# Rescheduling of the layer-1 sample score and transpose hooks inside the in1 projection

A Trainium2 kernel in Tile, reviewed for correctness before it was run.

## The reference

~~~python
import math
import jax, jax.numpy as jnp
from jax import lax
import numpy as np
D_MODEL = 1024
BATCH = 1
SEQ = 256
DEPTH = 2
DEC_BATCH = 8
DEC_SEQ = 1
PAST_LEN = 256
PAGE_SIZE = 128
HEAD_DIM = 64
MIX_WIDTH = D_MODEL
A_HEADS = (MIX_WIDTH // 2) // HEAD_DIM
A_WIDTH = A_HEADS * HEAD_DIM
B_WIDTH = MIX_WIDTH - A_WIDTH
B_GROUPS = 4
B_GROUP_DIM = B_WIDTH // B_GROUPS
CHUNK = 128
MOBA_BLOCK = 256
MOBA_TOPK = 3
ROPE_THETA = 500000.0
ROPE_DIMS = HEAD_DIM // 4
C_HEADS = (MIX_WIDTH // 2) // HEAD_DIM
C_WIDTH = C_HEADS * HEAD_DIM
D_WIDTH = MIX_WIDTH - C_WIDTH
POOL_WINDOWS = (2, 4, 8, 16)
POOL_GROUPS = len(POOL_WINDOWS)
POOL_GROUP_DIM = D_WIDTH // POOL_GROUPS
POOL_STATE = max(POOL_WINDOWS) - 1
Q_BLOCK = 128
D_FF = ((8 * D_MODEL // 3 + 255) // 256) * 256
CONV_W = 3
EPS = 1e-6
kernel_name = "moba_gmlp_stickbreaking_pool_convffn_step"
def rmsnorm(x, g):
    xf = x.astype(jnp.float32)
    y = xf * lax.rsqrt(jnp.mean(xf * xf, axis=-1, keepdims=True) + EPS)
    return (y * g).astype(x.dtype)
def layer_norm(x, g):
    xf = x.astype(jnp.float32)
    mu = jnp.mean(xf, axis=-1, keepdims=True)
    xc = xf - mu
    y = xc * lax.rsqrt(jnp.mean(xc * xc, axis=-1, keepdims=True) + EPS)
    return (y * g).astype(x.dtype)
def rope_partial(x, pos):
    half = ROPE_DIMS // 2
    inv_freq = ROPE_THETA ** (-(jnp.arange(half, dtype=jnp.float32) * 2.0 / ROPE_DIMS))
    ang = pos.astype(jnp.float32)[:, None] * inv_freq[None, :]
    cos = jnp.cos(ang)[None, :, None, :]
    sin = jnp.sin(ang)[None, :, None, :]
    xf = x.astype(jnp.float32)
    x1, x2, rest = xf[..., :half], xf[..., half:ROPE_DIMS], xf[..., ROPE_DIMS:]
    out = jnp.concatenate([x1 * cos - x2 * sin, x2 * cos + x1 * sin, rest], axis=-1)
    return out.astype(x.dtype)
def gather_pages(cache, page_table):
    g = cache[page_table]
    db, npg, pg = g.shape[0], g.shape[1], g.shape[2]
    return g.reshape(db, npg * pg, *g.shape[3:])
def moba_attention(q, k, v, q_pos):
    B, Tq, H, dh = q.shape
    L = k.shape[1]
    nb = -(-L // MOBA_BLOCK)
    pad = nb * MOBA_BLOCK - L
    kb = jnp.pad(k, ((0, 0), (0, pad), (0, 0), (0, 0))).reshape(B, nb, MOBA_BLOCK, H, dh)
    vb = jnp.pad(v, ((0, 0), (0, pad), (0, 0), (0, 0))).reshape(B, nb, MOBA_BLOCK, H, dh)
    kmean = jnp.mean(kb.astype(jnp.float32), axis=2)
    topk = min(MOBA_TOPK, nb)
    qb = Q_BLOCK if Tq % Q_BLOCK == 0 else Tq
    nqb = Tq // qb
    qs = q.reshape(B, nqb, qb, H, dh).transpose(0, 1, 3, 2, 4).reshape(B * nqb, H, qb, dh)
    ps = q_pos.reshape(nqb, qb)
    bidx = jnp.repeat(jnp.arange(B, dtype=jnp.int32), nqb)
    jidx = jnp.tile(jnp.arange(nqb, dtype=jnp.int32), B)
    scale = HEAD_DIM ** -0.5
    blk_off = jnp.arange(MOBA_BLOCK, dtype=jnp.int32)
    def one(args):
        qh, bi, ji = args
        pos = ps[ji]
        kbh = kb[bi].transpose(2, 0, 1, 3)
        vbh = vb[bi].transpose(2, 0, 1, 3)
        own = pos // MOBA_BLOCK
        gate = jnp.einsum('hqd,nhd->hqn', qh.astype(jnp.float32), kmean[bi])
        past = jnp.arange(nb)[None, None, :] < own[None, :, None]
        gate = jnp.where(past, gate, -jnp.inf)
        _, top = lax.top_k(gate, topk)
        top_ok = jnp.arange(topk)[None, None, :] < own[None, :, None]
        sel = jnp.concatenate([top, jnp.broadcast_to(own[None, :, None], (H, qb, 1))], axis=-1)
        ok = jnp.concatenate([jnp.broadcast_to(top_ok, (H, qb, topk)), jnp.ones((H, qb, 1), bool)], axis=-1)
        ks = jax.vmap(lambda kh, ih: kh[ih])(kbh, sel)
        vs = jax.vmap(lambda vh, ih: vh[ih])(vbh, sel)
        kpos = sel[..., None] * MOBA_BLOCK + blk_off
        mask = ok[..., None] & (kpos <= pos[None, :, None, None])
        s = jnp.einsum('hqd,hqjsd->hqjs', qh, ks).astype(jnp.float32) * scale
        s = jnp.where(mask, s, -jnp.inf)
        p = jax.nn.softmax(s.reshape(H, qb, -1), axis=-1).reshape(s.shape)
        return jnp.einsum('hqjs,hqjsd->qhd', p.astype(vs.dtype), vs)
    out = lax.map(one, (qs, bidx, jidx))
    return out.reshape(B, Tq, H, dh)
def stick_breaking_attention(q, k, v, q_pos):
    B, Tq, H, dh = q.shape
    L = k.shape[1]
    qb = Q_BLOCK if Tq % Q_BLOCK == 0 else Tq
    nqb = Tq // qb
    qs = q.reshape(B, nqb, qb, H, dh).transpose(1, 0, 2, 3, 4)
    ps = q_pos.reshape(nqb, qb)
    kpos = jnp.arange(L, dtype=jnp.int32)
    scale = HEAD_DIM ** -0.5
    def one(args):
        qh, pos = args
        z = jnp.einsum('bqhd,bkhd->bhqk', qh, k).astype(jnp.float32) * scale
        before = kpos[None, :] < pos[:, None]
        log_keep = jnp.where(before, jax.nn.log_sigmoid(-z), 0.0)
        later = lax.cumsum(log_keep, axis=3, reverse=True) - log_keep
        w = jnp.where(before, jnp.exp(jax.nn.log_sigmoid(z) + later), 0.0)
        return jnp.einsum('bhqk,bkhd->bqhd', w.astype(v.dtype), v)
    out = lax.map(one, (qs, ps))
    return out.transpose(1, 0, 2, 3, 4).reshape(B, Tq, H, dh)
def spatial_gating(u, v, sgu_w, sgu_b):
    B, T, _ = v.shape
    c = min(T, CHUNK)
    nc = T // c
    w = jnp.tril(sgu_w[:, :c, :c])
    vg = v.reshape(B, nc, c, B_GROUPS, B_GROUP_DIM)
    f = jnp.einsum('gts,bnsgd->bntgd', w, vg) + sgu_b[:, :c].T[None, None, :, :, None]
    return u * f.reshape(B, T, B_WIDTH)
def pool_mixer(u_prev, u_new, pos, pool_w, pool_scale):
    B, T, _ = u_new.shape
    P = u_prev.shape[1]
    u_all = jnp.concatenate([u_prev, u_new], axis=1).astype(jnp.float32)
    cs = jnp.pad(jnp.cumsum(u_all, axis=1), ((0, 0), (1, 0), (0, 0)))
    end = cs[:, P + 1:P + 1 + T]
    parts = []
    for g, w in enumerate(POOL_WINDOWS):
        sl = slice(g * POOL_GROUP_DIM, (g + 1) * POOL_GROUP_DIM)
        start = cs[:, P + 1 - w:P + 1 - w + T, sl]
        cnt = jnp.minimum(pos + 1, w).astype(jnp.float32)[None, :, None]
        parts.append((end[..., sl] - start) / cnt)
    pooled = jnp.concatenate(parts, axis=-1) - u_new.astype(jnp.float32)
    pooled = pooled.astype(u_new.dtype).reshape(B, T, POOL_GROUPS, POOL_GROUP_DIM)
    mixed = jnp.einsum('btgc,gcd->btgd', pooled, pool_w).reshape(B, T, D_WIDTH)
    return mixed * pool_scale
def moba_gmlp_mixer(x, pos, past_kv, norm_g, w_in, sgu_gain, sgu_w, sgu_b, w_out):
    B, T, _ = x.shape
    h = rmsnorm(x, norm_g)
    z = h @ w_in
    q, k, v, bu, bv = jnp.split(z, [A_WIDTH, 2 * A_WIDTH, 3 * A_WIDTH, 3 * A_WIDTH + B_WIDTH], axis=-1)
    q = rope_partial(q.reshape(B, T, A_HEADS, HEAD_DIM), pos)
    k = rope_partial(k.reshape(B, T, A_HEADS, HEAD_DIM), pos)
    v = v.reshape(B, T, A_HEADS, HEAD_DIM)
    new_kv = jnp.stack([k, v], axis=2)
    if past_kv is None:
        k_all, v_all = k, v
    else:
        k_all = jnp.concatenate([past_kv[:, :, 0], k], axis=1)
        v_all = jnp.concatenate([past_kv[:, :, 1], v], axis=1)
    a = moba_attention(q, k_all, v_all, pos).reshape(B, T, A_WIDTH)
    bvn = layer_norm(jax.nn.gelu(bv), sgu_gain)
    b_out = spatial_gating(jax.nn.gelu(bu), bvn, sgu_w, sgu_b)
    y = jnp.concatenate([a, b_out], axis=-1) @ w_out
    return x + y, new_kv, bvn
def sb_pool_mixer(x, pos, past_kv, pool_prev, norm_g, w_in, pool_w, pool_scale, w_out):
    B, T, _ = x.shape
    h = rmsnorm(x, norm_g)
    z = h @ w_in
    q, k, v, u = jnp.split(z, [C_WIDTH, 2 * C_WIDTH, 3 * C_WIDTH], axis=-1)
    q = q.reshape(B, T, C_HEADS, HEAD_DIM)
    k = k.reshape(B, T, C_HEADS, HEAD_DIM)
    v = v.reshape(B, T, C_HEADS, HEAD_DIM)
    new_kv = jnp.stack([k, v], axis=2)
    if past_kv is None:
        k_all, v_all = k, v
    else:
        k_all = jnp.concatenate([past_kv[:, :, 0], k], axis=1)
        v_all = jnp.concatenate([past_kv[:, :, 1], v], axis=1)
    c_out = stick_breaking_attention(q, k_all, v_all, pos).reshape(B, T, C_WIDTH)
    d_out = pool_mixer(pool_prev, u, pos, pool_w, pool_scale)
    new_pool = jnp.concatenate([pool_prev, u], axis=1)[:, -POOL_STATE:]
    y = jnp.concatenate([c_out, d_out], axis=-1) @ w_out
    return x + y, new_kv, new_pool
def conv_ffn(x, prev, norm_g, w_gate, w_up, conv_w, conv_b, w_down):
    T = x.shape[1]
    h = rmsnorm(x, norm_g)
    g = h @ w_gate
    g_all = jnp.concatenate([prev, g], axis=1)
    gc = sum(conv_w[i] * g_all[:, i:i + T] for i in range(CONV_W)) + conv_b
    a = jax.nn.gelu(gc) * (h @ w_up)
    return x + a @ w_down, g_all[:, -(CONV_W - 1):]
def setup_inputs(seed: int = 0) -> dict:
    key = jax.random.key(seed)
    ks = jax.random.split(key, 32)
    f32 = jnp.float32
    nrm = lambda k, shape, s: jax.random.normal(k, shape, f32) * s
    n_pages = PAST_LEN // PAGE_SIZE
    n_used = DEC_BATCH * n_pages
    n_phys = n_used + n_used // 4
    perm = jax.random.permutation(ks[0], n_phys)
    page_table = perm[:n_used].reshape(DEC_BATCH, n_pages).astype(jnp.int32)
    in0 = 3 * A_WIDTH + 2 * B_WIDTH
    in1 = 3 * C_WIDTH + D_WIDTH
    return {
        "x_prompt": nrm(ks[1], (BATCH, SEQ, D_MODEL), 1.0),
        "x_sample": nrm(ks[2], (DEC_BATCH, DEC_SEQ, D_MODEL), 1.0),
        "cache_l0_kv": nrm(ks[3], (n_phys, PAGE_SIZE, 2, A_HEADS, HEAD_DIM), 1.0),
        "cache_l1_kv": nrm(ks[4], (n_phys, PAGE_SIZE, 2, C_HEADS, HEAD_DIM), 1.0),
        "page_table": page_table,
        "state_l1_pool": nrm(ks[5], (DEC_BATCH, POOL_STATE, D_WIDTH), 1.0),
        "state_ffn_conv": nrm(ks[6], (DEPTH, DEC_BATCH, CONV_W - 1, D_FF), 1.0),
        "l0_norm": 1.0 + nrm(ks[7], (D_MODEL,), 0.02),
        "l0_w_in": nrm(ks[8], (D_MODEL, in0), D_MODEL ** -0.5),
        "l0_sgu_gain": 1.0 + nrm(ks[9], (B_WIDTH,), 0.02),
        "l0_sgu_w": nrm(ks[10], (B_GROUPS, CHUNK, CHUNK), CHUNK ** -0.5),
        "l0_sgu_b": 1.0 + nrm(ks[11], (B_GROUPS, CHUNK), 0.1),
        "l0_w_out": nrm(ks[12], (MIX_WIDTH, D_MODEL), MIX_WIDTH ** -0.5),
        "l1_norm": 1.0 + nrm(ks[13], (D_MODEL,), 0.02),
        "l1_w_in": nrm(ks[14], (D_MODEL, in1), D_MODEL ** -0.5),
        "l1_pool_w": nrm(ks[15], (POOL_GROUPS, POOL_GROUP_DIM, POOL_GROUP_DIM), POOL_GROUP_DIM ** -0.5),
        "l1_pool_scale": 1.0 + nrm(ks[16], (D_WIDTH,), 0.1),
        "l1_w_out": nrm(ks[17], (MIX_WIDTH, D_MODEL), MIX_WIDTH ** -0.5),
        "ffn_norm": 1.0 + nrm(ks[18], (DEPTH, D_MODEL), 0.02),
        "ffn_w_gate": nrm(ks[19], (DEPTH, D_MODEL, D_FF), D_MODEL ** -0.5),
        "ffn_w_up": nrm(ks[20], (DEPTH, D_MODEL, D_FF), D_MODEL ** -0.5),
        "ffn_conv_w": nrm(ks[21], (DEPTH, CONV_W, D_FF), CONV_W ** -0.5),
        "ffn_conv_b": nrm(ks[22], (DEPTH, D_FF), 0.02),
        "ffn_w_down": nrm(ks[23], (DEPTH, D_FF, D_MODEL), D_FF ** -0.5),
        "final_norm": 1.0 + nrm(ks[24], (D_MODEL,), 0.02),
    }
def reference(x_prompt, x_sample, cache_l0_kv, cache_l1_kv, page_table, state_l1_pool, state_ffn_conv,
              l0_norm, l0_w_in, l0_sgu_gain, l0_sgu_w, l0_sgu_b, l0_w_out,
              l1_norm, l1_w_in, l1_pool_w, l1_pool_scale, l1_w_out,
              ffn_norm, ffn_w_gate, ffn_w_up, ffn_conv_w, ffn_conv_b, ffn_w_down, final_norm):
    pos_p = jnp.arange(SEQ, dtype=jnp.int32)
    pos_s = PAST_LEN + jnp.arange(DEC_SEQ, dtype=jnp.int32)
    past0 = gather_pages(cache_l0_kv, page_table)
    past1 = gather_pages(cache_l1_kv, page_table)
    bp = x_prompt.shape[0]
    pool_zero = jnp.zeros((bp, POOL_STATE, D_WIDTH), x_prompt.dtype)
    conv_zero = jnp.zeros((bp, CONV_W - 1, D_FF), x_prompt.dtype)
    xp, xs = x_prompt, x_sample
    conv_p, conv_s = [], []
    for layer in range(DEPTH):
        if layer % 2 == 0:
            xp, kv0_p, _ = moba_gmlp_mixer(xp, pos_p, None, l0_norm, l0_w_in, l0_sgu_gain, l0_sgu_w, l0_sgu_b, l0_w_out)
            xs, kv0_s, sgu_v_s = moba_gmlp_mixer(xs, pos_s, past0, l0_norm, l0_w_in, l0_sgu_gain, l0_sgu_w, l0_sgu_b, l0_w_out)
        else:
            xp, kv1_p, pool_p = sb_pool_mixer(xp, pos_p, None, pool_zero, l1_norm, l1_w_in, l1_pool_w, l1_pool_scale, l1_w_out)
            xs, kv1_s, pool_s = sb_pool_mixer(xs, pos_s, past1, state_l1_pool, l1_norm, l1_w_in, l1_pool_w, l1_pool_scale, l1_w_out)
        xp, cp = conv_ffn(xp, conv_zero, ffn_norm[layer], ffn_w_gate[layer], ffn_w_up[layer], ffn_conv_w[layer], ffn_conv_b[layer], ffn_w_down[layer])
        xs, cs = conv_ffn(xs, state_ffn_conv[layer], ffn_norm[layer], ffn_w_gate[layer], ffn_w_up[layer], ffn_conv_w[layer], ffn_conv_b[layer], ffn_w_down[layer])
        conv_p.append(cp)
        conv_s.append(cs)
    y_prompt = rmsnorm(xp, final_norm)
    y_sample = rmsnorm(xs, final_norm)
    ffn_conv_p = jnp.stack(conv_p, axis=0)
    ffn_conv_s = jnp.stack(conv_s, axis=0)
    return (y_prompt, y_sample, kv0_p, kv0_s, sgu_v_s, kv1_p, kv1_s, pool_p, pool_s, ffn_conv_p, ffn_conv_s)
_drawn_inputs = setup_inputs
def setup_inputs(seed=0):
    import zlib
    import numpy as np
    out = dict(_drawn_inputs(seed))
    spreads = {}
    factors = {'l0_sgu_gain': 2.974, 'l1_norm': 2.681, 'ffn_conv_b': 4.341, 'final_norm': 2.851}
    for name, (base, spread) in spreads.items():
        noise = np.random.default_rng([zlib.crc32(name.encode()), seed]).standard_normal(out[name].shape)
        drawn = base * np.exp(spread * noise) if base else spread * noise
        out[name] = __import__('jax').numpy.asarray(drawn.astype(out[name].dtype))
    for name, factor in factors.items():
        out[name] = (out[name] * factor).astype(out[name].dtype)
    return out
~~~

## The kernel before

This version passed the check below.

Parts that the change does not touch are left out, as marked.

~~~python
from contextlib import ExitStack
import numpy as np
import concourse.bass as bass
import concourse.tile as tile
from concourse import mybir
from concourse._compat import with_exitstack
F32 = mybir.dt.float32
F32R = mybir.dt.float32r
BF16 = mybir.dt.bfloat16
I32 = mybir.dt.int32
AF = mybir.ActivationFunctionType
ALU = mybir.AluOpType
AX = mybir.AxisListType
PSUM = bass.MemoryType.PSUM
P = 128
D = 1024
KD = D // P
SEQ = 256
NS = 8
T = SEQ + NS
TP = 272
WP = 144
X0 = 7
W0 = 2
HD = 64
NH = 8
PAST = 256
PAGE = 128
NPG = PAST // PAGE
NPHYS = 20
DFF = 2816
NF = DFF // P
EPS = 1e-6
MMB = 4
KQ, MQ = 5, 6
WARM = 15
NEG = -1e30
SCALE = HD ** -0.5
POOLW = (2, 4, 8, 16)
NST = 15
# ... lines 41 to 67 left out
_PHASES = _phases()
_NB = sum(len(o) for _, o in _PHASES)
C8 = 6
_CHUNKS = [8] * C8 + [16] * ((_NB - 8 * C8) // 16)
assert sum(_CHUNKS) == _NB
_COLS = {"in0": {"q": 0, "k": 4, "v": 8, "bu": 12, "bv": 16}, "in1": {"q": 0, "k": 4, "v": 8, "u": 12}}
# ... lines 74 to 102 left out
_FIRST = [((0, 2), (0, 1)), ((2, 6), (1, 1)), ((6, 8), (1, 2)), ((8, 12), (2, 2)), ((12, 16), (2, 3)), ((16, 20), (3, 4)), ((20, 24), (4, 5)), ((0, 0), (5, 8))]
# ... lines 104 to 114 left out
_VEC = {}
# ... lines 116 to 122 left out
_NVEC = _vec_layout()
_CST = {}
def _consts():
# ... lines 126 to 137 left out
    C, S = np.ones((P, T), f), np.zeros((P, T), f)
# ... lines 139 to 143 left out
    _EDGE = np.zeros((P, 384), f)
    _EDGE[r[1:], r[1:]], _EDGE[r, 2 * P + r] = 1, 1
    _ROPE = np.ascontiguousarray(np.concatenate([C, S], 1))
# ... lines 147 to 153 left out
    add("icnt", np.concatenate([np.tile((f(1) / np.minimum(np.arange(16) + 1, w).astype(f))[None, :], (P, 1)) for w in POOLW], 1))
    return np.ascontiguousarray(np.concatenate(parts, 1))
_CST_ARR = _consts()
_INS = [
# ... lines 158 to 162 left out
_OUTS = [
# ... lines 164 to 168 left out
def tile_decoder_step(ctx: ExitStack, tc: tile.TileContext, a):
# ... lines 170 to 181 left out
    con = ctx.enter_context(tc.tile_pool(name="con", bufs=1))
    rawp = ctx.enter_context(tc.tile_pool(name="rawp", bufs=3))
    gap0 = ctx.enter_context(tc.tile_pool(name="gap0", bufs=1))
    wsh = ctx.enter_context(tc.tile_pool(name="wsh", bufs=4))
    gap1 = ctx.enter_context(tc.tile_pool(name="gap1", bufs=1))
    wsl = ctx.enter_context(tc.tile_pool(name="wsl", bufs=4))
    gap2 = ctx.enter_context(tc.tile_pool(name="gap2", bufs=1))
    up = ctx.enter_context(tc.tile_pool(name="up", bufs=24))
    pp = ctx.enter_context(tc.tile_pool(name="pp", bufs=5))
    sm = ctx.enter_context(tc.tile_pool(name="sm", bufs=3))
    drp = ctx.enter_context(tc.tile_pool(name="drp", bufs=1, space=bass.MemoryType.DRAM))
    psm = ctx.enter_context(tc.tile_pool(name="psm", bufs=MMB, space=PSUM))
    psa = ctx.enter_context(tc.tile_pool(name="psa", bufs=8 - MMB, space=PSUM))
    def f4(name, shape=(P, 4, T), dt=F32):
        return up.tile(list(shape), dt, tag="u", name=name)
# ... lines 197 to 200 left out
    def at(name):
        return psa.tile([P, 512], F32, tag="at", name=name)
    X = con.tile([P, KD, T], F32, name="X")
    VEC = con.tile([P, _NVEC], F32, name="VEC")
    CST = con.tile([P, _CST_ARR.shape[1]], F32, name="CST")
    PT = con.tile([1, NS * NPG], I32, name="PT")
    CSTATE = con.tile([P, 2, 2, NF, NS], F32, name="CSTATE")
    C0 = con.tile([P, 2, NF, NS], F32, name="C0")
    PALL = con.tile([P, 4, NS, 16], F32, name="PALL")
    def mmb(name):
        return psm.tile([P, 512], F32, tag="mm", name=name)
# ... lines 212 to 224 left out
    NT = _NB // 8
# ... lines 226 to 228 left out
    gap0.tile([P, 32], F32, name="gap0")
    gap1.tile([P, 48], F32, name="gap1")
    gap2.tile([P, 40], F32, name="gap2")
    def wtiles(tt):
        return [p.tile([P, 8, WP], F32R, tag=f"w{x}", name=f"w{x}{tt}")[:, :, W0:W0 + P] for p, x in ((wsh, "h"), (wsl, "l"))]
    def by_block(w):
        return w.rearrange("p (b c) -> p b c", c=P)
    def raw(ci):
        if ci not in raws:
            n = _CHUNKS[ci] * P
            r = f4(f"raw{ci}", (P, n)) if ci < C8 else rawp.tile([P, n], F32, tag="raw", name=f"raw{ci}")
# ... lines 240 to 243 left out
    LOOK = {19: 1, 21: 2, 105: 2, 106: 2, 107: 2, 108: 1, 109: 1, 110: 0, 111: 2}
    NEAR = (3, 5, 10, 12, 15, 16, 17, 18)
# ... lines 246 to 297 left out
    def run(order, rhs, evac, hooks=None, ahead=None):
# ... lines 299 to 303 left out
        for m, k in order:
# ... lines 305 to 308 left out
            if m not in ps:
                ps[m] = at(f"mm{i}") if i in spare else psm.tile([P, 512], F32, tag="mm", name=f"mm{i}")
                first = True
                if ahead and m[1] == KD - 2:
                    e = m[0], KD - 1
                    ps[e] = psm.tile([P, 512], F32, tag="mm", name=f"mm{i}_ahead")
# ... lines 315 to 345 left out
    CS = f4("ropecs", (P, 2, T))
# ... lines 347 to 365 left out
    GAIN = first[0][0]
# ... lines 367 to 374 left out
    ones = con.tile([P, P], F32, name="ones")
    g.memset(ones, 1.0)
    onesr = con.tile([P, P], F32R, name="onesr")
    epst = con.tile([P, 1], F32, name="epst")
# ... lines 379 to 386 left out
    class Norm:
        def __init__(self, name):
            self.name, self.acc = name, None
        def add(self, m):
            q = sm.tile([P, T], F32, tag="sq", name=f"sq_{self.name}{m}")
# ... lines 392 to 394 left out
            elif m == 1:
                n = sm.tile([P, T], F32, tag="acc", name=f"acc_{self.name}", bufs=2)
# ... lines 397 to 400 left out
        def split(self):
            self.hl = [sm.tile([P, T], F32R, tag=f"n{x}", name=f"n{x}_{self.name}", bufs=1) for x in "hl"]
# ... lines 403 to 405 left out
    def rstd_of(parts, scale, name, pin=False, bank=None, w=None):
# ... lines 407 to 411 left out
        R = sm.tile([P, T], F32, tag="R", name=f"R_{name}", bufs=2)
# ... lines 413 to 416 left out
    def behind(i, j):
        tc.add_manual_dep(i.ins, j.ins.name, mybir.DependencyInfo(mybir.DependencyClass.NoSync, mybir.DependencyReason.DATA), reason="order")
# ... lines 419 to 471 left out
    PZ = con.tile([P, NPG, NS, 32], F32, name="PZ")
# ... lines 473 to 486 left out
    class Turn:
# ... lines 488 to 494 left out
        def write(self):
            self.far = drp.tile([P, 1024], F32, tag=self.name, name=f"{self.name}_far")
# ... lines 497 to 515 left out
    def conv_prep(l):
        cw = vec("cw")
        w = lambda i: cw[:, (l * 3 + i) * NF:(l * 3 + i + 1) * NF].unsqueeze(2).to_broadcast([P, NF, NS])
        t = sm.tile([P, NF, NS], F32, tag="cprep", name=f"cprep{l}", bufs=1)
# ... lines 520 to 522 left out
    def ffn(l, xg, nrm, down_evac, hooks=None, ahead=None):
        cw, cb = vec("cw"), vec("cb")
        wc = lambda i, j: cw[:, (l * 3 + i) * NF + j:(l * 3 + i) * NF + j + 1]
        cvo = sm.tile([P, NF, 10], F32, tag="cvo", name=f"cvo{l}", bufs=1)
# ... lines 527 to 529 left out
        R = None
        nrm.split()
        def norm():
            nonlocal R
            R = nrm.finish()
            gelu_set()
        def evac(m, o):
            n, j = m
            if n == "g":
                wk = f4(f"wk{l}_{j}", (P, 2, T))
                C = wk[:, 0, :]
                G = wk[:, 1, :]
# ... lines 542 to 549 left out
            else:
                wk = half.pop(j)
                C, A = wk[:, 0, :], wk[:, 1, :]
# ... lines 553 to 579 left out
    def final():
# ... lines 581 to 584 left out
        sq = sm.tile([P, T], F32, tag="R", name="sq_last", bufs=2)
        L = KD - 1
# ... lines 587 to 601 left out
        def rest():
            acc = nrm.acc
            p = [mmb(f"ns_fin{b}") for b in range(2)]
            Y = [f4(f"y{i}", (P, w)) for i, w in enumerate((D, D + KD * NS))]
# ... lines 606 to 615 left out
            R = [sm.tile([P, w], F32, tag=f"Rf{b}", name=f"R_fin{b}", bufs=1) for b, w in enumerate((1, 1, NS))]
# ... lines 617 to 720 left out
    def norm0():
        R = rstd_of([sq0[1][:, 0, :]], 1.0 / D, "n0", True)
# ... lines 723 to 728 left out
    mask0 = con.tile([P, 384], F32, name="mask0")
# ... lines 730 to 737 left out
    def in0_evac(m, o):
# ... lines 739 to 742 left out
        if n in "qk":
            d = (q4 if n == "q" else k4)[:, t, :]
            z = pp.tile([P, T], F32, tag="p", name=f"rz_{n}{t}")
# ... lines 746 to 769 left out
    def s_soft(h, ps):
        st = sm.tile([P, 4], F32, tag="st", name=f"st0_{h}")
        pr = pp.tile([P, 384], F32, tag="p", name=f"p0_{h}")
# ... lines 773 to 811 left out
    def sm_soft():
        own = sm.tile([P, 4, 32], F32, tag="own", name="own", bufs=1)
# ... lines 814 to 820 left out
        st = sm.tile([P, 2], F32, tag="sts", name="sts", bufs=1)
        turned["most"] = v.tensor_reduce(st[:, 0:1], pS[:, :L1], AX.X, ALU.max, negate=True)
        behind(turned["most"], turned["bsq"])
        pr = pp.tile([P, L1], F32, tag="p", name="psamp")
# ... lines 825 to 827 left out
        ow = sm.tile([P, 4 * NS], F32, tag="ow", name="ow", bufs=1)
        v.tensor_scalar(ow, cst("sm"), pr[:, PAST:L1], None, ALU.mult)
        st0["ps"], st0["ow"] = pr, ow
    def sm_tr():
# ... lines 832 to 838 left out
        ob = sm.tile([P, 4, NS], F32, tag="ob", name="ob", bufs=1)
# ... lines 840 to 842 left out
    def sm_out():
        osam = sm.tile([P, 4, NS], F32, tag="osam", name="osam", bufs=1)
# ... lines 845 to 853 left out
    def sum4(e, t4, name):
        acc = sm.tile([P, T], F32, tag="acc", name=name, bufs=2)
# ... lines 856 to 860 left out
    def parts(x, name):
        h, l = [sm.tile([P, T], F32R, tag=f"n{e}", name=f"n{e}_{name}", bufs=1) for e in "hl"]
# ... lines 863 to 873 left out
    def gm_var():
# ... lines 875 to 877 left out
        mu = sm.tile([P, T], F32, tag="sq", name="mu")
# ... lines 879 to 884 left out
    def gm_norm():
# ... lines 886 to 888 left out
        bvn = sm.tile([P, 4, NS], F32, tag="bvn", name="bvn", bufs=1)
# ... lines 890 to 949 left out
    blk(123, s_own, 0)
    blk(123, gm_square)
    for h in range(4, 8):
        blk(136, s_squares, h)
    blk(133, v_squares, (0, 1))
    blk(136, v_squares, (2, 3))
    blk(140, s_own, 1)
    blk(96, sgu_load)
    blk(62, gm_mean)
    blk(120, gm_var)
    blk(124, sm_score)
    blk(124, sm_soft)
    blk(135, gm_norm)
    blk(137, gm_gelu)
    blk(143, sm_tr)
    blk(156, lambda: late(a["bvn"], st0["bvn"]))
    for t in range(4):
        blk((150, 150, 151, 152)[t], gm_tr, t)
    blk(152, gm_own)
    for t in range(4):
        blk((154, 154, 157, 157)[t], gm_gate, t)
    for t in range(3):
        blk((138, 145, 153)[t], gm_bu, t)
        blk((154, 154, 157)[t], gm_mul, t)
    run(orders["in0"], pick(xg), in0_evac, hk)
    hk = Hooks()
    for m in range(0, KD, 2):
        blk(2, late_x, m)
    blk(1, gm_bu, 3)
    blk(1, gm_mul, 3)
    blk(5, late, a["k0"], k4)
    blk(5, late, a["v0"], v4)
    blk(24, late, a["cs"], CSTATE[:, :, 1])
    for i in range(2):
        blk(8, sample_av_of(st0, PZ, vtiles, i, "l0"))
    for t in range(4):
        blk(8, s_av, t)
    blk(12, sm_out)
    blk(44, lnexp)
    late(CSTATE, a["cstate"].rearrange("p (l i j s) -> p l i j s", l=2, i=2, j=NF))
    for l in range(2):
        conv_prep(l)
    xg, nrm, evac = residual(vec("f0"), "f0")
    run(orders["out0"], pick([catA, catB]), evac, hk)
    norm_f = nrm
    xg1, nrm1, evac = residual(vec("n1"), "n1")
    ktiles, kload = page_list(a["kt1"], "K1")
    vtiles, vload = page_list(a["vp1"], "V1")
    hk = Hooks()
    for n in range(8):
        hk.at(n, drip_of(kload, 2))
    ffn(0, xg, norm_f, evac, hk)
    late(PALL, a["pstate"].rearrange("p (g s i) -> p g s i", g=4, s=NS))
    xg = xg1
    nrm1.split()
    q4, k4, v4 = f4("q4b"), f4("k4b"), f4("v4b")
    vt = f4("vt1", (P, 2, 512))
    catA, catB = [], []
    pw, pws = f4("pw", (P, 4, P)), f4("pws", (P, 2, 4, P), F32R)
    late(pw, a["poolw"].rearrange("p (g d) -> p g d", d=P))
    pwh, pwl = pws[:, 0], pws[:, 1]
    plp = sm.tile([P, 4, NST], F32, tag="plp", name="plp", bufs=1)
    icnt = cst("icnt").rearrange("p (g i) -> p g i", g=4)
    st1 = {}
    qz1 = sample_z("l1")
    R = None
    def norm1():
        nonlocal R
        R = nrm1.finish()
        sigmoid_set()
    edge = f4("edge", (P, 384))
    late(edge, a["edge"])
    keeps = [con.tile([P, 385], F32, name=f"keep{i}") for i in range(2)]
    for z in keeps:
        g.memset(z[:, P:P + 1], 0.0)
        g.memset(z[:, 384:385], 0.0)
    def stick(w, z, t):
        n, keep = 384, keeps[t % 2]
        for a0, a1 in ((1, P), (P + 1, n)):
            s.activation(keep[:, a0:a1], z[:, a0:a1], AF.Sigmoid, scale=-1.0)
        s.activation(w, z, AF.Sigmoid)
        v.tensor_tensor_scan(keep[:, 1:n][:, ::-1], keep[:, 1:n][:, ::-1], edge[:, 1:][:, ::-1], 0.0, ALU.mult, ALU.max)
        turned["z", t] = v.tensor_tensor(w, w, keep[:, 1:], ALU.mult)
    def stick_all(w, z):
        n = PAST
        keep = sm.tile([P, T], F32, tag="sq", name="keep_s")[:, :n]
        s.activation(keep, z, AF.Sigmoid, scale=-1.0)
        s.activation(w, z, AF.Sigmoid)
        v.tensor_tensor_scan(keep[:, ::-1], keep[:, ::-1], edge[:, P:P + 1].to_broadcast([P, n]), 1.0, ALU.mult, ALU.max)
        v.tensor_tensor(w[:, :n - 1], w[:, :n - 1], keep[:, 1:], ALU.mult)
    turn1 = [Turn("turn1a")]
    def z_qk(t):
        pss = [at(f"Z1_{2 * t + i}") for i in range(2)]
        hd = [(q4[b:b + 64, t, :], k4[b:b + 64, t, :]) for b in (0, 64)]
        for ps, (qh, kh) in zip(pss, hd):
            pe.matmul(ps[:, 0:P], qh[:, 0:P], kh[:, 0:P], start=True, stop=False, skip_group_check=True)
        for ps, (qh, kh) in zip(pss, hd):
            pe.matmul(ps[:, P:384], qh[:, P:SEQ], kh[:, 0:SEQ], start=False, stop=True, skip_group_check=True)
        for i, ps in enumerate(pss):
            w = st1["w", 2 * t + i] = pp.tile([P, 384], F32, tag="p", name=f"w1_{2 * t + i}")
            stick(w, ps[:, :384], 2 * t + i)
        if t == 2:
            turn1.append(Turn("turn1b"))
        if t == 1:
            z_squares(0)
        if t == 3:
            lnexp()
    def z_squares(n):
        for i in range(4):
            j = turned["w", 2 * n + 1] = turn1[n].squares(i, st1["w", 4 * n + i])
            if n:
                behind(j, turned["v", 0])
    def z_own(n):
        pt = at(f"pt1_own{n}")
        own = f4(f"pT1_own{n}", (P, 4, P))
        for i in range(4):
            pe.transpose(pt[:, i * P:(i + 1) * P], st1.pop(("w", 4 * n + i))[:, SEQ:384], ident)
        turned[f"own{n}"] = s.activation(own, pt.rearrange("p (i q) -> p i q", q=P), AF.Copy)
        st1["own", n] = own
    def z_av(t):
        if t == 0:
            catA.extend(mv("catA1"))
        pav = at(f"pav1_{t}")
        for h in (2 * t, 2 * t + 1):
            av(pav, lambda c, h: vt[:, c, h * HD:(h + 1) * HD], turn1[h // 4].of(h % 4), st1["own", h // 4][:, h % 4, :], h)
        halves(catA[0][:, t, :SEQ], catA[1][:, t, :SEQ], pav[:, :SEQ])
    def zs_score():
        ps = mmb("sc1")
        sample_score(ps, sample_q(qz1, q4, lambda o, i: s.activation(o, i, AF.Copy)), ktiles, range(NS))
        w = st1["zs"] = pp.tile([P, PAST], F32, tag="p", name="zs")
        stick_all(w, ps[:, :PAST])
    def zs_tr():
        pP = mmb("pP1")
        for pg in range(NPG):
            pe.transpose(pP[:, pg * P:(pg + 1) * P], st1["zs"][:, pg * P:(pg + 1) * P], ident)
        to_pz(pP, AF.Copy)
        st1["msk"] = f4("msk1", (P, 512))
    def zs_out():
        osam = sm.tile([P, 4, NS], F32, tag="osam", name="osam1", bufs=1)
        for b, q, po in sample_out(st1["msk"], "l1"):
            s.activation(osam[b:b + 64, :, q:q + 4], po, AF.Copy)
        halves(catA[0][:, :, SEQ:T], catA[1][:, :, SEQ:T], osam)
    PW = 16
    U, A, B = [f4(f"pool{x}", (P, 4, PW + SEQ)) for x in "uab"]
    for z in (U, A, B):
        g.memset(z[:, :, 0:PW], 0.0)
    pl = f4("pl")
    def pool_in(t, o):
        v.tensor_tensor(U[:, t, PW:], o[:, :SEQ], R[:, :SEQ], ALU.mult)
        v.tensor_tensor(PALL[:, t, :, NST], o[:, SEQ:T], R[:, SEQ:T], ALU.mult)
    def pool_sum():
        g.tensor_copy(plp, U[:, :, PW + SEQ - NST:])
        src = U
        for t, W in enumerate(POOLW):
            d = A if t % 2 == 0 else B
            v.tensor_tensor(d[:, t:, PW:], src[:, t:, PW:], src[:, t:, PW - W // 2:PW + SEQ - W // 2], ALU.add)
            src = d
            v.scalar_tensor_tensor(pl[:, t, :SEQ], src[:, t, PW:], 1.0 / W, U[:, t, PW:], ALU.mult, ALU.subtract)
            ss = sm.tile([P, NS], F32, tag="ss", name=f"ss{t}", bufs=2)
            v.tensor_reduce(ss, PALL[:, t, :, 16 - W:16], AX.X, ALU.add)
            v.scalar_tensor_tensor(pl[:, t, SEQ:T], ss, 1.0 / W, PALL[:, t, :, NST], ALU.mult, ALU.subtract)
        for e, src in enumerate((A, B)):
            hd = sm.tile([P, 2, 16], F32, tag="hd", name=f"hd{e}", bufs=2)
            v.tensor_tensor(hd, src[:, e::2, PW:PW + 16], icnt[:, e::2, :], ALU.mult)
            v.tensor_tensor(pl[:, e::2, :16], hd, U[:, e::2, PW:PW + 16], ALU.subtract)
    plx = []
    def pool_split():
        catB.extend(mv("catB1"))
        plx.extend(mv("plx"))
        halves(*plx, pl)
    def pool_mix(t):
        pm = mmb(f"pm{t}")
        h, l = [z[:, t, :] for z in plx]
        for i, (w, x) in enumerate(((pwl, h), (pwh, l), (pwh, h))):
            pe.matmul(pm[:, :T], w[:, t, :], x, start=i == 0, stop=i == 2)
        full = st1["mix", t] = sm.tile([P, T], F32, tag="acc", name=f"pmix{t}", bufs=2)
        s.activation(full, pm[:, :T], AF.Copy, scale=vec("ps")[:, t:t + 1])
        if t < 2:
            mix_split(t)
    def mix_split(t):
        hh, full = catB[0][:, t, :], st1.pop(("mix", t))
        i = s.activation(hh, full, AF.Copy)
        if t > 1:
            behind(i, turned["own1"])
        g.tensor_tensor(catB[1][:, t, :], full, hh.bitcast(F32), ALU.subtract)
    def in1_evac(m, o):
        n, t = m
        if n == "q":
            v.scalar_tensor_tensor(q4[:, t, :], o, SCALE, R, ALU.mult, ALU.mult)
        elif n == "u":
            pool_in(t, o)
        else:
            turned[n, t] = v.tensor_tensor((k4 if n == "k" else v4)[:, t, :], o, R, ALU.mult)
    hk = Hooks()
    fixed[0] = True
    blk = lambda b, f, *x: hk.at(b / 8 - 1, f, *x)
    blk(14, norm1)
    blk(33, pool_sum)
    for n in range(8):
        blk(40 + 8 * n, drip_of(vload, 2))
    blk(72, zs_score)
    for t in range(4):
        blk((83, 103)[t // 2], z_qk, t)
    blk(82, zs_tr)
    blk(102, z_own, 0)
    blk(103, turn1[0].write)
    blk(105, raw, 60)
    blk(105, z_squares, 1)
    blk(112, turn1[0].read)
    blk(119, lambda: turn1[1].write())
    blk(127, lambda: turn1[1].read())
    blk(84, late, a["poolp"], plp)
    blk(84, late, a["pools"], PALL)
    blk(112, late, a["k1"], k4)
    blk(50, halves, pwh, pwl, pw)
    blk(73, pool_split)
    for i, b in enumerate((79, 81, 95, 98)):
        blk(b, pool_mix, i)
    for t, b in enumerate((113, 123, 127)):
        blk(b, lambda t=t: v_pair(vt, v4[:, t, :], t, "v1", mmb))
    run(orders["in1"], pick(xg), in1_evac, hk)
    hk = Hooks()
    blk(2, z_own, 1)
    for t in (2, 3):
        blk(2, mix_split, t)
    blk(3, lambda: v_pair(vt, v4[:, 3, :], 3, "v1"))
    for i in range(2):
        blk(8, sample_av_of(st1, PZ, vtiles, i, "l1"))
    for t in range(4):
        blk(8, z_av, t)
    blk(12, zs_out)
    blk(12, late, a["v1"], v4)
    xg, nrm, evac = residual(vec("f1"), "f1")
    run(orders["out1"], pick([catA, catB]), evac, hk)
    norm_f = nrm
    evac, rest, ahead = final()
    ffn(1, xg, norm_f, evac, None, ahead)
    rest()
def _lay(inp):
    f = {n: np.asarray(x) for n, x in inp.items()}
    x = np.concatenate([f["x_prompt"].reshape(SEQ, D), f["x_sample"].reshape(NS, D)])
    col = lambda w: w.reshape(-1, P).T
    kt = lambda c: c[:, :, 0].reshape(NPHYS, P, 4, P).transpose(0, 3, 2, 1).reshape(NPHYS, P, 512)
    vecs = {"n1": col(f["l1_norm"]), "f0": col(f["ffn_norm"][0]), "f1": col(f["ffn_norm"][1]),
            "fin": col(f["final_norm"]), "sg": col(f["l0_sgu_gain"]), "ps": col(f["l1_pool_scale"]),
            "cw": col(f["ffn_conv_w"].reshape(-1)), "cb": col(f["ffn_conv_b"].reshape(-1)),
            "w00": np.tile(f["l0_sgu_w"][:, 0, 0][None, :], (P, 1)), "b00": np.tile(f["l0_sgu_b"][:, 0][None, :], (P, 1))}
    ws = _pack_weights(f["l0_w_in"], f["l0_w_out"], f["l1_w_in"], f["l1_w_out"], f["ffn_w_gate"], f["ffn_w_up"], f["ffn_w_down"])
    xt = x.T.reshape(KD, P, T).transpose(1, 0, 2)
    return {
        "w": np.concatenate(ws[C1:]),
        "xw": _pack_first(col(f["l0_norm"]), xt, ws),
        "x": xt.reshape(P, KD * T),
        "vec": np.concatenate([vecs[n] for n in _VEC], 1),
        "cst": _CST_ARR,
        "rope": _ROPE,
        "edge": _EDGE,
        "kt0": kt(f["cache_l0_kv"]), "vp0": f["cache_l0_kv"][:, :, 1].reshape(NPHYS, P, 512),
        "kt1": kt(f["cache_l1_kv"]), "vp1": f["cache_l1_kv"][:, :, 1].reshape(NPHYS, P, 512),
        "pt": f["page_table"].reshape(1, NS * NPG),
        "cstate": f["state_ffn_conv"].reshape(2, NS, 2, NF, P).transpose(4, 0, 2, 3, 1).reshape(P, -1),
        "pstate": np.pad(f["state_l1_pool"].reshape(NS, NST, 4, P).transpose(3, 2, 0, 1), ((0, 0), (0, 0), (0, 0), (0, 1))).reshape(P, -1),
        "sgu": np.concatenate([f["l0_sgu_w"].transpose(2, 0, 1).reshape(P, 512), np.tile(f["l0_sgu_b"].reshape(1, 512), (P, 1))], 1),
        "poolw": f["l1_pool_w"].transpose(1, 0, 2).reshape(P, 512),
    }
def kernel(**inputs):
    import concourse.bacc as _bacc
    from concourse.bass_utils import run_bass_kernel_spmd as _run
    nc = _bacc.Bacc("TRN2", target_bir_lowering=False, num_devices=1)
    lay = _lay(inputs)
    arrays, aps = {}, {}
    for n, arr in lay.items():
        arr = np.ascontiguousarray(arr)
        arrays["in_" + n] = arr
        aps[n] = nc.dram_tensor("in_" + n, arr.shape, mybir.dt.from_np(arr.dtype), kind="ExternalInput").ap()
    for n, shape in _OUTS:
        aps[n] = nc.dram_tensor("out_" + n, shape, F32, kind="ExternalOutput").ap()
    with tile.TileContext(nc, schedule_with_timeline_sim=True) as tc:
        tile_decoder_step(tc, aps)
    r = _run(nc, [arrays], core_ids=[0])
    o = {n: np.asarray(r.results[0]["out_" + n]) for n, _ in _OUTS}
    y = o["y"]
    y = np.concatenate([y[:, :D], y[:, D:2 * D], y[:, 2 * D:].reshape(P, KD, NS).transpose(2, 1, 0).reshape(NS, D)])
    def kv(k, w):
        st = np.stack([o[k].transpose(2, 1, 0).reshape(T, NH, HD), o[w].transpose(2, 1, 0).reshape(T, NH, HD)], 1)
        return st[None, :SEQ], st[SEQ:, None]
    kv0p, kv0s = kv("k0", "v0")
    kv1p, kv1s = kv("k1", "v1")
    bvn = o["bvn"].transpose(2, 1, 0).reshape(NS, 1, 512)
    poolp = o["poolp"].transpose(2, 1, 0).reshape(1, NST, 512)
    pools = o["pools"][..., 1:].transpose(2, 3, 1, 0).reshape(NS, NST, 512)
    cvp, cvs = [], []
    for l in range(2):
        cv = o[f"cv{l}"].transpose(2, 1, 0).reshape(10, DFF)
        cs = o["cs"][:, l].transpose(2, 1, 0).reshape(NS, DFF)
        cvp.append(cv[None, 0:2])
        cvs.append(np.stack([cs, cv[2:10]], 1))
    out = (y[None, :SEQ], y[SEQ:, None], kv0p, kv0s, bvn, kv1p, kv1s, poolp, pools, np.stack(cvp), np.stack(cvs))
    return tuple(np.ascontiguousarray(z) for z in out)
~~~

## The change

The change moves the sample half of the stick-breaking attention later in the layer-1 input projection. `zs_score` now starts beside the first prompt score pairs at block 83, and `zs_tr` runs at block 102 beside the first `z_own`. The blocks around 72 to 82 are left to the pool split and pool mix, and the sample transpose falls where other attention transposes already run. The arithmetic is unchanged.

~~~diff
--- before.py
+++ after.py
@@ -1146,12 +1146,12 @@
     blk(14, norm1)
     blk(33, pool_sum)
     for n in range(8):
         blk(40 + 8 * n, drip_of(vload, 2))
-    blk(72, zs_score)
+    blk(83, zs_score)
     for t in range(4):
         blk((83, 103)[t // 2], z_qk, t)
-    blk(82, zs_tr)
+    blk(102, zs_tr)
     blk(102, z_own, 0)
     blk(103, turn1[0].write)
     blk(105, raw, 60)
     blk(105, z_squares, 1)
~~~

## The check

The check is the build for the chip, then a run in the instruction-level simulator with its race detector on. The run must end, and the outputs must be finite and agree with the reference within bounds. The ways it can end:

A. it passes
B. a data race: two accesses to the same memory (SBUF, PSUM or DRAM) that nothing orders, a PSUM bank conflict among them
C. a semaphore race: a wait that different increments can meet, or an increment or clear that is not ordered with a wait and can change what the wait sees
D. deadlock or hang: instructions wait on each other for ever, whether the build finds the cycle, the simulator stops, or the run times out
E. NaN or inf turns up in an output or on the way
F. wrong values: finite, but they differ from the reference by more than the check allows
G. a read of memory that was never written or still holds another tile's data, or an access out of bounds
H. the build refuses the kernel: no space, an operand or instruction that the hardware rules do not allow, or a check of the builder such as low-precision accumulation
I. the chip stops the program with an error

## The review, before the run

Only two hook positions differ, so the risks are data order, slot lifetimes and PSUM banks.

**Data order.**
- `zs_score` needs all of `q4`, the K1 pages and `qz1`. It was legal at block 72, so it is legal at 83.
- `zs_tr` reads `st1["zs"]`, which is set at 83. It fills `PZ`, whose layer-1 reader `sample_av_of(st1, PZ, ...)` is at block 8 of out1.
- `st1["msk"]` is created in `zs_tr` and used by `zs_out` in out1. These orders hold.
- Both sigmoids of `stick_all` still precede `lnexp()`, which `z_qk(3)` calls at 103.
- No `behind` edge in the visible code names a sample-score instruction, so the move closes no visible ordering cycle.

**Tag "p", `bufs=5`.** Previously `zs` was consumed before w1_0 to w1_3 were written. Now `zs` and four `w1_` tiles are live together, which is exactly five. The sixth first write is w1_4, from `z_qk(2)` at 103. `zs_tr` and `z_own(0)` both come at 102 and free slots without needing another "p" tile. This closes with no spare slot.

**Tag "sq", 3 buffers.** `keep_s` is the only visible user in this phase. `edge` stays live until `z_qk(3)`.

**PSUM "mm", 4 banks.** If projection groups run one after another here, block 83 holds the k2 group, pm0, pm1 and `sc1`. That is four even if both pool mixes are still unfinished. `pP1` at 102 drains by an ACT copy. The "at" banks are untouched by the moved code.

**Tag "u", `bufs=24`.** This deserves the least trust. The K1 pages now stay live across `pool_split` at 73, where before `zs_score` freed them at 72. A count just before 73, inferring hidden helpers from sizes:
- xg hi/lo: 4
- q4 and k4: 2
- pws, edge, pl: 3
- qz1: 1
- K1, two 2 KiB pages per slot: 8
- V1, drips at 40, 48, 56, 64, 72: 5

The total is 23. U, A and B are released after `pool_sum`, and `pw` after the `halves` at 50. v4 and vt are not yet written, so they hold no slot.

`halves(*plx, pl)` then wants two slots while `pl` is still held, which is 25. The high half gets slot 24. The low half must wait for a K1 tile, and so for `zs_score`.

The question is whether `zs_score` waits on the pool path. `sc1` must be first written after pm0 and pm1, which share its tag. The first matmul of `pool_mix` is the pair `(pwl, h)`, which needs only the high half. So pm0 and pm1 can both receive their first write, and `sc1` takes the fourth bank. Its matmuls read K1, K1 tiles are released, and the low half proceeds. `catB1` and the V1 drip at 80 queue behind it, and `zs_score` needs neither.

The margin is one slot. One more hidden live "u" tile would block the high half too. Then pm0 could not start, `sc1` would queue behind pm0, and K1 would never be freed: a cycle found at build. A pinned PE order across hooks would do the same through the second pool matmul. `fixed[0] = True` is not visible enough to exclude that, though ready work may normally be reordered.

**Other checks.**
- Races: every moved access goes through tracked tiles.
- Uninitialised reads: `keep[:, 1:]` is sliced from a 256-wide view that was fully written.
- Numerics: same operations and operands.
- SBUF space: no tile is added or enlarged.

Chances: A 0.56, B 0.01, C 0.01, D 0.37, E 0.01, F 0.01, G 0.01, H 0.01, I 0.01.

Forecast: A

## The result

The version deadlocked.

~~~text
DeadlockException: Deadlock detected!
Tile wh107_4496 (needed by I-4498, InstActivation from kernel.py::259) is waiting for a slot of tag 'wh' of pool 'wsh' (bufs=4); all of that tag's slots are held by wh103_4344, wh104_4381, wh105_4414, wh106_4449.
Tile plx_l_4460 (needed by I-4462, InstTensorTensor from kernel.py::421) is waiting for a slot of tag 'u' of pool 'up' (bufs=24); all of that tag's slots are held by K1_0_3391, K1_10_3569, K1_12_3600, K1_14_3633, K1_2_3426, K1_4_3458, K1_6_3492, K1_8_3523, V1_0_4306, V1_2_4341, V1_4_4376, V1_6_4411, V1_8_4444, edge_4098, k4b_4089, pl_4113, plx_h_4459, pws_4093, q4b_4088, qz_l1_4096, xg_n10_h_1751, xg_n10_l_1752, xg_n11_h_1753, xg_n11_l_1754.
If the tiles on a line above must be live at the same time, raise bufs= for their tag or give some of them another tag.
  line 1227, in kernel: with tile.TileContext(nc, schedule_with_timeline_sim=True) as tc:
~~~

## The repair

A later version passed the same check. Against the failing version:

~~~diff
--- before.py
+++ after.py
@@ -1140,19 +1140,19 @@
             pool_in(t, o)
         else:
             turned[n, t] = v.tensor_tensor((k4 if n == "k" else v4)[:, t, :], o, R, ALU.mult)
     hk = Hooks()
     fixed[0] = True
     blk = lambda b, f, *x: hk.at(b / 8 - 1, f, *x)
     blk(14, norm1)
     blk(33, pool_sum)
     for n in range(8):
-        blk(40 + 8 * n, drip_of(vload, 2))
+        blk((40, 48, 56, 64, 84, 88, 92, 97)[n], drip_of(vload, 2))
     blk(83, zs_score)
     for t in range(4):
         blk((83, 103)[t // 2], z_qk, t)
     blk(102, zs_tr)
     blk(102, z_own, 0)
     blk(103, turn1[0].write)
     blk(105, raw, 60)
     blk(105, z_squares, 1)
     blk(112, turn1[0].read)
~~~

## Why

The fault is `blk(83, zs_score)` set against the unchanged `blk(73, pool_split)` and `blk(40 + 8 * n, drip_of(vload, 2))`. `zs_score` is what releases the eight K1 tiles. At block 72 it stood before the pool split in code order; at 83 it stands after it.

The tag `u` has 24 slots. The tool lists every holder:
- four `xg_n10`/`xg_n11` tiles: 4
- `q4b` and `k4b`: 6
- `pws`, `edge`, `pl`: 9
- `qz_l1`: 10
- K1_0 to K1_14: 18
- V1_0 to V1_8, the drips at 40, 48, 56, 64 and 72: 23
- `plx_h`: 24

`halves(*plx, pl)` writes two tiles while it still reads `pl`, so the demand there is 25. The waiter is `plx_l`, for I-4462.

In code order the K1 tiles were loaded long before. `pool_split` comes at 73, `pool_mix(0)` at 79 and the score at 83. So `plx_l` comes after the K1 tiles it waits on and before the hook that would release them. The other visible holders cannot help:
- `pl` is released only once `plx_l` is written.
- `pws` is needed until `pool_mix(3)` at 98.
- `edge` serves `stick` and `stick_all`.
- The V1 tiles serve out1.

The cycle needs one more edge: the score held behind `plx_l`. `pool_mix(0)` issues `(pwl, h), (pwh, l), (pwh, h)`, and its second matmul reads `plx_l`. If PE work keeps code order here, the score's matmuls cannot pass it.

The second tool line fits this. By dimensions, and assuming tiles are numbered through the phases in run order, in0 takes 20 weight tiles, out0 8 and the first FFN 66. Then wh103 is the tenth tile of in1, blocks 72 to 79. That it is still held means some access to it had not been placed, which fits projection matmuls near `pool_mix(0)` having stopped. wh107 comes after wh103 to wh106 in code order and waits for one of them.

Its writer, I-4498, is an InstActivation. `zs_score` also begins with ACT copies, through `s.activation(o, i, AF.Copy)`. An ACT order could therefore hold the score behind wh107 as well.

The evidence does not settle which edge closes the cycle. The code behind `fixed[0] = True` is not shown, and the message lists slot waits only. It has no line for `mm`, so a PSUM bank shortage is not among the reported waits.

The repair keeps `blk(83, zs_score)` and `blk(102, zs_tr)`, so neither later position is wrong in itself. It replaces the drip positions with `(40, 48, 56, 64, 84, 88, 92, 97)[n]`. The fifth drip, V1_8, moves from 72 to 84. Then 22 tiles are live before the split, `plx_h` is the 23rd and `plx_l` the 24th. The later V1 drips follow the score in code, when K1 can be released.

At the pool split the demand now fits: both halves get a slot with no release from later code. By that count it is the move of the fifth drip that makes the room. If `catB1` takes tag `u` as `plx` does, its two tiles, first written by `pool_mix(0)` at 79, find only the slot of `pl` free, so its low half still waits for K1. Its writer is `g.tensor_tensor`, and the repaired version passed with that wait.

The sixth drip (80 to 88 in the new list) came after `plx_l` in code and did not take its slot. Whether it also had to move past 83 is not settled. The last two (88 to 92, 96 to 97) already followed the score and have no shown part in the reported wait.

Putting `zs_score` back at 72 would put the K1 release ahead of the pool split again, as in the passing version. That with `zs_tr` left at 102 is not run.

## On a chip

The build refuses the kernel, so by the tool message no program reaches a chip to hang there. If such an order were emitted with waits, the chip would not rescue it: the Trainium skill's page "TensorE: Matmul & The Clock Gate" says matmuls start and complete in program order, so a later score matmul could not overtake a blocked pool matmul.

## The review in hindsight

The review found the shortage exactly. Its count of 23, its 24th slot for the high half and its blocked low half match the tool's list tile for tile. It chose A all the same, with D at 0.37.

The step that went wrong is: "So pm0 and pm1 can both receive their first write, and `sc1` takes the fourth bank. Its matmuls read K1, K1 tiles are released, and the low half proceeds." A free PSUM bank was taken as enough for the score to run. That assumes the score at 83 may overtake a stalled `(pwh, l)` matmul at 79. The review named the opposite case itself: "A pinned PE order across hooks would do the same through the second pool matmul." It then relied on reordering.

"The margin is one slot" holds for the high half alone. For both halves the demand was 25 against 24, already one over, and safe only if later code ran first.

The weight tag was not counted at all. `wsh` has `bufs=4`, `wh107` is written by an InstActivation as the tool shows, and `zs_score` opens with ACT copies. The line that writes the weight tiles was not printed, but a second queue that could stop was: `pool_mix(0)` at 79 has an ACT copy of `pm`, ahead of the score's ACT copies at 83. The hidden scheduling code is no fault of the review.

## What to carry to other kernels

When a consumer is moved later, count every slot of its input tiles' tag at each allocation it now trails. If the peak exceeds `bufs` and the release comes from code after the waiter, treat that as a likely deadlock unless the code shows that the releasing work can run first on every engine it needs. A free PSUM bank does not show that, since work on the same engine may be stuck ahead of it. Delaying a prefetch that is needed much later can bring the demand at such an allocation back within the slots, as the drip at 72 moved to 84 did for the pool split here.
